# A change to a kernel

A Trainium2 kernel in raw Bass. Each change is traced through the code before it is run; then its result is given, and at the end why.

## The inputs

From the reference program:

~~~python
D_MODEL = 1024
BATCH = 1
SEQ = 256
DEPTH = 1
HEAD_DIM = 64
N_BRANCHES = 4
BRANCH_WIDTH = D_MODEL // 4
A_HEADS = BRANCH_WIDTH // HEAD_DIM
A_PATTERNS = ((128, 1), (512, 4), (2048, 16))
A_BLOCK = 128
B_HEADS = BRANCH_WIDTH // HEAD_DIM
B_LATENT = D_MODEL // 16
IDX_HEADS = 8
IDX_DIM = 32
TOPK_MAX = 256
TOPK_DIV = 4
Q_BLOCK = 128
C_HEADS = 4
C_KEY_DIM = 32
C_VAL_DIM = BRANCH_WIDTH // C_HEADS
C_GATE_RANK = 16
C_GATE_TAU = 16.0
C_CHUNK = 64
D_HEADS = 4
D_HEAD_SIZE = BRANCH_WIDTH // D_HEADS
D_DECAY_RANK = 16
D_ICLR_RANK = 16
D_GATE_RANK = 32
D_GN_EPS = 64e-5
D_IN_WIDTH = 3 * BRANCH_WIDTH + D_DECAY_RANK + D_ICLR_RANK + D_GATE_RANK
RPB_BUCKETS = 32
RPB_MAX_DIST = 2048
RPB_HEADS = A_HEADS + B_HEADS
MOE_GROUPS = 4
MOE_PER_GROUP = 8
MOE_EXPERTS = MOE_GROUPS * MOE_PER_GROUP
MOE_TOPK = 2
MOE_HIDDEN = 256
DN_ALPHA = (2 * DEPTH) ** 0.25
DN_BETA = (8 * DEPTH) ** -0.25
LN_EPS = 1e-5
IN_WIDTH = sum(w for _, w in IN_SPLITS)
DEPTH_2 = 2
GRID_W = 64
def setup_inputs(seed=0):
    out = dict(first_inputs(seed))
    for name, value in second_inputs(seed + 1).items():
        if name != "x":
            out[name + "_2"] = value
    return out
def setup_inputs(seed=0):
    import zlib
    import numpy as np
    out = dict(_drawn_inputs(seed))
    spreads = {}
    factors = {'b_kv_gain': 5.534,
     'c_a_up': 2.863,
     'c_norm_gain': 4.887,
     'd_w2': 4.626,
     'd_a0': 6.289,
     'd_k_k': 8.0,
     'd_k_a': 4.491,
     'd_gn_w': 6.473,
     'd_gn_b': 8.0,
     'ln_b': 3.063,
     'router_g_bias': 8.0,
     'router_e_bias': 7.97,
     'ctx_2': 5.646,
     'l0_q_gain_2': 8.0,
     'l0_k_gain_2': 8.0,
     'l0_rpb_2': 8.0,
     'l0_ln1_b_2': 2.796,
     'l0_conv_b_2': 8.0,
     'l0_ln2_b_2': 2.796,
     'l1_cq_gain_2': 8.0,
     'l1_ckv_gain_2': 8.0,
     'l1_w_uq_2': 5.625,
     'l1_ln1_b_2': 2.926,
     'l1_conv_b_2': 36.273,
     'l1_ln2_b_2': 2.868}
    for name, (base, spread) in spreads.items():
        noise = np.random.default_rng([zlib.crc32(name.encode()), seed]).standard_normal(out[name].shape)
        drawn = base * np.exp(spread * noise) if base else spread * noise
        out[name] = __import__('jax').numpy.asarray(drawn.astype(out[name].dtype))
    for name, factor in factors.items():
        out[name] = (out[name] * factor).astype(out[name].dtype)
    return out
~~~

## The kernel

This version passes the check below. Parts that the changes do not touch are left out, as marked.

~~~python
import math
from contextlib import ExitStack
import numpy as np
import concourse.bass as bass
from concourse import mybir
F32 = mybir.dt.float32
F32R = mybir.dt.float32r
ALU = mybir.AluOpType
ACT = mybir.ActivationFunctionType
AX = mybir.AxisListType
P = 128
D = 1024
# ... lines 13 to 19 stand in the diff
NP = 3
# ... lines 21 to 29 left out
ADA = 6 * D
CH = 64
NCH = S // CH
# ... lines 33 to 42 left out
IN_BLOCKS = ["iq0", "iq1", "ik", "iw", "ckv", "bq0", "bq1", "small", "dr0", "dr1", "dk0", "dk1", "dv0", "dv1",
             "cq", "ck", "cv0", "cv1", "cg0", "cg1", "aq0", "aq1", "ak0", "ak1", "av0", "av1"]
R_W, R_A, R_G, R_C = 0, 32, 64, 96
def stream_plan():
# ... lines 47 to 51 left out
    first, at = {}, 0
    for name, n in order:
# ... lines 54 to 60 stand in the diff
    for e in range(EXPERTS):
        tiles += [("gate", e), ("up", e)]
# ... lines 63 to 65 left out
def columns(items):
    at, out = 0, {}
# ... lines 68 to 86 left out
def build(nc, wall, consts, params, xin, ctxin, rpb_pad, out, upto=99):
    first, n_tiles, stage_tiles = stream_plan()
    split_order = [first[st] + n for st in SPLIT for n in range(stage_tiles[st])]
    split_at = {t: i for i, t in enumerate(split_order)}
# ... lines 91 to 93 left out
    def run_end(t):
        while t < n_tiles and (t in split_at) == ((t - 1) in split_at or t == 0):
            t += 1
        return t
    with ExitStack() as ctx:
        def sb(name, shape, dtype=F32):
            return ctx.enter_context(nc.sbuf_tensor(name, shape, dtype))
        def as_f32r(name, cols):
            return nc.alloc_sbuf_tensor_at(name, [P, cols], F32R, offset=nc.sbuf_base - 4 * cols)
        sems = {}
        def sem(name):
            if name not in sems:
                sems[name] = ctx.enter_context(nc.semaphore(name))
            return sems[name]
        ring = sb("ring", [P, RING, TILE])
        w_hi = sb("w_hi", [P, SPLIT_RING, TILE], F32R)
        w_lo = sb("w_lo", [P, SPLIT_RING, TILE], F32R)
# ... lines 111 to 116 stand in the diff
        SC1 = sb("SC1", [P, 2, 2, 8, 2])
        SV = sb("SV", [P, 96])
        arena_n = 17472
        AR = sb("AR", [P, arena_n])
        ARR = as_f32r("AR_f32r", arena_n)
        ada_mat = sb("ada_mat", [P, 2, P])
        ps = [ctx.enter_context(nc.psum_tensor(f"bank{b}", [P, 512], F32))[:, :] for b in range(NBANK)]
        def c_(name):
            o, n = CONST[name]
            return con[:, o:o + n]
        def p_(name):
            o, n = PARAM[name]
            return par[:, o:o + n]
        class Arena:
            def __init__(self, region, size, start=0, region_f32r=None):
                self.region, self.size, self.at, self.region_f32r = region, size, start, region_f32r
            def take_f32r(self, *shape):
                return self.take(*shape, region=self.region_f32r)
            def take(self, *shape, region=None):
                n = int(np.prod(shape))
                a = (self.region if region is None else region)[:, self.at:self.at + n]
                self.at += n
                assert self.at <= self.size, (self.at, self.size)
                if len(shape) == 1:
                    return a
                names = "abcde"[:len(shape)]
                return a.rearrange(f"p ({' '.join(names)}) -> p {' '.join(names)}",
                                   **{k: v for k, v in zip(names[1:], shape[1:])})
        Z = BIG[:, 0:4096]
        SQ = BIG[:, 4096:8192]
        HB = BIG[:, 8192:12288]
        X1 = XC[:, :, 0:S]
        a1 = Arena(AR, arena_n)
        F = {}
        for name, n in (("iq", 2), ("ik", 1), ("ckv", 1), ("bq", 2), ("cq", 1), ("ck", 1), ("cg", 2), ("aq", 2),
                        ("ak", 2)):
            F[name] = a1.take(n, S)
        cv = a1.take(2, 256)
        av = a1.take(2, 256)
        vb = a1.take(2, 256)
        iw = a1.take(2, 8)
        dS = a1.take(7, S)
        ysT = a1.take(4, 2, S)
        small_act = a1.take(S)
        rows8 = a1.take(512)
        DZ = {n: a1.take(2, S) for n in ("w", "a", "g")}
        c_z = a1.take(S)
        a1_common = a1.at
        dF = a1.take(7, S + 1)
        dF_end = a1.at
        bA = Arena(BIG, 12288)
# ... lines 168 to 171 left out
        rel = bA.take(2, 2, S)
        score = bA.take(2, S)
        work = bA.take(2, 2, S)
        top8 = bA.take(2, 8)
        selm = bA.take(2, S)
        cC = Arena(BIG, 12288)
        C = {n: cC.take(S) for n in ("zb", "ab", "ln", "la", "cum", "ec", "en", "ed", "qd", "ki", "kd")}
        c_kdt = cC.take(2, P)
        c_att = cC.take(4, 2, CH)
# ... lines 181 to 191 left out
        cU = Arena(AR, arena_n, a1_common)
        U = {n: dU.take(8, CH) for n in ("N", "A", "GRB", "GAK", "GRK", "Vt", "Bt", "Kt")}
        U |= {n: cU.take(8, CH) for n in ("D", "Dt", "D2", "D2t", "D4", "D4t", "Z", "W", "Lo")}
        U["D8"], U["D8t"] = U["D"], U["Dt"]
# ... lines 196 to 206 stand in the diff
            return z, sq
        lnst = sb("lnst", [P, 3, 512])
        aM = Arena(AR, arena_n, 0, ARR)
        gate_bc = aM.take(EXPERTS, S)
        m_sg = aM.take(2, 2, S)
        m_t = aM.take(2, 2, S)
        mh_hi = aM.take_f32r(2, 2, S)
# ... lines 214 to 250 left out
        yT1 = Z[:, 2048:4096].rearrange("p (k t) -> p k t", k=KC)
# ... lines 252 to 258 stand in the diff
        w_ready = [sem(f"weights_in_slot{s}") for s in range(RING)]
# ... lines 260 to 266 left out
        for br, (fq, fk, fv) in enumerate(((F["aq"], F["ak"], av), (F["bq"], None, vb))):
# ... lines 268 to 311 left out
        FAM2 = ["D2", "D2t", "Z1", "W1", "D4", "D4t", "Z2", "W2", "D8", "D8t", "Z3", "W3", "Pm", "Pt", "P2t", "Y1", "T"]
# ... lines 313 to 321 stand in the diff
        add(*att_order("att1", 16))
# ... lines 323 to 345 left out
        for half, chunks in enumerate((range(UP_A), range(UP_A, FF))):
# ... lines 347 to 355 left out
        for half, chunks in enumerate((range(UP_A), range(UP_A, FF))):
# ... lines 357 to 360 left out
        job, at, uses = {}, 0, [0] * NBANK
# ... lines 362 to 373 left out
        def bank(eng, name):
            b, use = job[name]
            eng.wait_ge(bank_ready[b], use)
            return ps[b]
# ... lines 378 to 380 left out
        def frees(ins, name):
            ins.then_inc(bank_free[job[name][0]], 1)
# ... lines 383 to 386 left out
        def _(sp):
            for t in range(RING):
                if t == 1:
                    sp.wait_ge(sem("x_in"), 16)
                sp.dma_start(ring[:, t, :], wall[t]).then_inc(w_ready[t], 16)
            t = RING
            while t < n_tiles:
# ... lines 394 to 398 left out
                if rounds > 1:
                    with sp.Fori(0, rounds) as r:
                        for q in range(RING):
                            sp.wait_ge(freed, r * RING + (place[old] + q + 1))
                            sp.dma_start(ring[:, (t + q) % RING, :], wall[r * RING + (t + q)])\
                                .then_inc(w_ready[(t + q) % RING], 16)
                    t += rounds * RING
                while t < end:
                    sp.wait_ge(freed, place[t - RING] + 1)
                    sp.dma_start(ring[:, t % RING, :], wall[t]).then_inc(w_ready[t % RING], 16)
                    t += 1
            for k in range(KC):
                sp.wait_ge(sem("result_chunks"), k + 1)
                sp.dma_start(out[k], X1[:, k, :]).then_inc(sem("stored"), 16)
# ... lines 413 to 419 stand in the diff
                gp_.dma_start(bass.AP(scr_t5.tensor, h * P * 512, [[P * 512, 1], [512, P], [1, 512]]),
                              rows8[h:h + 1, :].unsqueeze(1).broadcast_to([1, P, 512])).then_inc(sem("t5_rows"), 16)
            gp_.wait_ge(sem("t5_rows"), 16 * 8)
            for i in range(2):
                src = bass.AP(scr_t5.tensor, 255 - P * i, [[511, P], [P * 512, 8], [1, S]])
                gp_.dma_start(bias1[:, :, i, :], src).then_inc(sem("bias1"), 16)
            n = 0
            for l in range(2):
# ... lines 428 to 439 stand in the diff
            gp_.dma_start(gate_bc, bass.AP(scr_gate.tensor, 0, [[0, P], [S, EXPERTS], [1, S]])).then_inc(sem("gate_bc"), 16)
            gp_.wait_ge(sem("na_rows"), 16)
            gp_.wait_ge(sem("moe_hidden"), EXPERTS)
            for h in range(8):
                for i in range(2):
                    for r in range(2):
                        src = bass.AP(scr_na.tensor, h * CH * 896 + (3 - 2 * i - r) * P + 63,
                                      [[895, CH], [P, 4], [1, CH]])
                        dst = na_bias[64 * r:64 * r + 64, h, i, :].rearrange("p (a b) -> p a b", a=4)
                        gp_.dma_start(dst, src).then_inc(sem("na_bias"), 16)
        @block.tensor
        def _(pe):
            state = {"tile": None, "held": 1, "pending": None, "at": 0}
            def open_(name):
                b, use = job[name]
                while plan[state["at"]] in ("MOE", "BANK4"):
                    state["at"] += 1
                assert plan[state["at"]] == name, (plan[state["at"]], name)
                state["at"] += 1
                if use > 1:
                    pe.wait_ge(bank_free[b], use - 1)
                return ps[b]
            def mm(o, lhsT, rhs, start=True, stop=True, done=None, **kw):
                ins = nc.tensor.matmul(o, lhsT, rhs, start=start, stop=stop, **kw)
                note(ins, done)
# ... lines 465 to 470 left out
            def release():
                if state["held"]:
                    free = w_used if state["tile"] in split_at else w_free
                    more = 0
                    if state["pending"] is not None:
                        assert state["pending"][0] is free
                        more = state["pending"][1]
                    state["pending"] = (free, state["held"] + more)
                    state["held"] = 0
            def tile(stage, n):
                t = first[stage] + n
                if t != state["tile"]:
# ... lines 483 to 485 left out
                    if t in split_at:
                        pe.wait_ge(w_split, split_at[t] + 1)
                    else:
                        pe.wait_ge(w_ready[t % RING], 16 * (t // RING + 1))
# ... lines 490 to 492 left out
                return ring[:, t % RING, :]
            def hold(stage, n0, n):
# ... lines 495 to 504 stand in the diff
                    if n == 2 and done is not None:
                        ins.then_inc(done, 1)
                    elif n == 0:
                        note(ins, None)
            def split_product(o, w, blk, x_hi, x_lo, start, stop, done=None, **kw):
                cs = slice(blk * P, (blk + 1) * P)
                split_sum(o, (w[0][:, cs], w[1][:, cs]), (x_hi, x_lo), start, stop, done, **kw)
            def split_linear(name, stage, n0, nk, x, o, each=None):
                for k in range(nk):
                    if each is not None:
                        pe.wait_ge(each[0], each[1] + k + 1)
                    w = tile(stage, (n0 + k) // BLOCKS)
                    split_product(o, w, (n0 + k) % BLOCKS, x[0][:, k, :], x[1][:, k, :], k == 0, k == nk - 1,
                                  bank_ready[job[name][0]] if k == nk - 1 else None)
            def wblk(stage, n):
                return tile(stage, n // BLOCKS)[:, (n % BLOCKS) * P:(n % BLOCKS + 1) * P]
            def linear(name, stage, n0, nk, x, o=None, done=True):
                b = open_(name) if o is None else o
                for k in range(nk):
                    mm(b, wblk(stage, n0 + k), x(k), k == 0, k == nk - 1, name if done and k == nk - 1 else None)
            def transpose(o, i, ident, done=None):
                note(nc.tensor.transpose(o, i, ident), done)
            ident = c_("ident")
            def attention(st, specs, before, ukv=None):
                for item in att_order(st, len(specs)):
                    if item[0] == "kT":
                        h = item[1]
                        b = open_(item)
                        for k in range(2):
                            mm(b[0:64, :], ukv[2 + k][:, h * 64:h * 64 + 64],
                               ckv1[:, k, :], k == 0, k == 1, item if k == 1 else None)
                        continue
                    _, what, i = item
                    s = specs[i]
                    b = open_(item)
                    nk = s["nk"]
# ... lines 541 to 556 left out
            def norm_sums(which, n):
                z, sq = ln_bufs(n)
                release()
                for what, src in (("mean", z), ("var", sq)):
                    b = open_((what, which))
                    for k in range(KC):
# ... lines 563 to 592 stand in the diff
                    r = slice(32 * q, 32 * q + 32)
                    for m in range(2):
                        mm(b[:, m * S:(m + 1) * S], F["iq"][r, m, i * P:(i + 1) * P], F["ik"][r, 0, :],
                           done=("ix", i, q) if m else None)
            pe.wait_ge(sem("small_act"), 4)
            for name, r0, k in (("dw", R_W, 16), ("da", R_A, 16), ("dg", R_G, 32)):
                b = open_(name)
                for m in range(2):
                    mm(b[:, m * S:(m + 1) * S], p_("lora")[r0:r0 + k, m * P:(m + 1) * P], small_act[r0:r0 + k, :],
                       done=name if m else None)
# ... lines 603 to 617 stand in the diff
            attention("att1", att1, lambda i: None)
# ... lines 619 to 724 left out
            for name, src, s_ in (("bonus", bn, "d_bonus_in"), ("ymean", yT, "d_y"), ("yvar", DD["t"], "d_ysq")):
                b = open_(name)
                pe.wait_ge(sem(s_), 1)
# ... lines 728 to 755 stand in the diff
            for t in range(2):
# ... lines 757 to 828 left out
                    w = tile("l0in", n)
# ... lines 830 to 841 left out
                w = tile("l0in", 14 + k // 2)
# ... lines 843 to 917 left out
                evacuated(pe, ("kT", i // 2))
# ... lines 919 to 924 stand in the diff
                b = open_(("l1out", m))
                linear(("l1out", m), "l1out", m * KC, KC, lambda k: yT1[:, k, :], b[:, 0:S])
# ... lines 927 to 930 left out
        def _(act):
            seq = [0]
            chain = sem("act_seq")
            def step(ins, name=None):
                if name is None:
                    seq[0] += 1
                    ins.then_inc(chain, 1)
                    act.wait_ge(chain, seq[0])
                else:
                    counts[name] = counts.get(name, 0) + 1
                    ins.then_inc(sem(name), 1)
                    act.wait_ge(sem(name), counts[name])
            counts = {}
            def tell(ins, name):
                counts[name] = counts.get(name, 0) + 1
                ins.then_inc(sem(name), 1)
            f = nc.scalar.activation
# ... lines 948 to 954 stand in the diff
                    if i >= SPLIT_RING:
                        act.wait_ge(w_used, i - SPLIT_RING + 1)
                    f(w_hi[:, i % SPLIT_RING, :], ring[:, t % RING, :], ACT.Copy).then_inc(w_high, 1)
                fed[0] = max(fed[0], upto_)
            def attention(st, specs, Pb, PT, L):
                n = len(specs)
                for i in range(n + NP):
                    if i < n:
# ... lines 963 to 965 left out
                        if i >= NP:
                            b, use = job[(st, "T", i - NP)]
                            act.wait_ge(bank_ready[b], use)
# ... lines 969 to 1007 left out
            act.dma_start(X1, xin.rearrange("k p t -> p k t")).then_inc(sem("x_in"), 16)
# ... lines 1009 to 1017 stand in the diff
                for nm in ("iq", "bq", "cg", "aq", "ak"):
# ... lines 1019 to 1039 stand in the diff
                    if n >= 2:
                        act.wait_ge(sem("rel_used"), n - 1)
                    else:
                        act.wait_ge(sem("ckv_normed"), 1)
# ... lines 1044 to 1056 left out
            frees(f(DZ["g"], bank(act, "dg").rearrange("p (a b) -> p a b", a=2), ACT.Copy), "dg")
            frees(f(c_z, bank(act, "ca")[:, 0:S], ACT.Copy), "ca")
# ... lines 1059 to 1069 stand in the diff
            if upto <= 1:
# ... lines 1071 to 1128 left out
            for m in range(KC):
# ... lines 1130 to 1137 stand in the diff
                act.wait_ge(sem("ln_out"), k + 1)
                tell(f(mx_hi[:, k, :], X1[:, k, :], ACT.Copy), "x_high")
            def highs(c, n, r=None):
                for i in range(c, c + n):
                    need = 16 * ((moe0 + i) // RING + 1)
                    act.wait_ge(w_ready[(moe0 + i) % RING], need if r is None else r * (16 * 12 // RING) + need)
                    q = split0 + i
                    if q >= SPLIT_RING:
                        act.wait_ge(w_used, q - SPLIT_RING + 1 if r is None else r * 12 + (q - SPLIT_RING + 1))
                    f(w_hi[:, q % SPLIT_RING, :], ring[:, (moe0 + i) % RING, :], ACT.Copy).then_inc(w_high, 1)
# ... lines 1148 to 1300 left out
        def _(dve):
# ... lines 1302 to 1306 left out
            def low(i, t, r_need):
                dve.wait_ge(w_high, r_need)
                V.tensor_tensor(w_lo[:, i % SPLIT_RING, :], ring[:, t % RING, :],
# ... lines 1310 to 1316 stand in the diff
            def rest(o, x, high):
                return V.tensor_tensor(o, x, high.bitcast(F32), ALU.subtract)
            def step(ins, name=None):
                if name is None:
                    seq[0] += 1
                    ins.then_inc(chain, 1)
                    dve.wait_ge(chain, seq[0])
                else:
                    counts[name] = counts.get(name, 0) + 1
                    ins.then_inc(sem(name), 1)
                    dve.wait_ge(sem(name), counts[name])
            def tell(ins, name):
                counts[name] = counts.get(name, 0) + 1
                ins.then_inc(sem(name), 1)
            def attention(st, specs, Pb, L):
                n = len(specs)
                for i in range(n + NP + 1):
                    if st == "att3" and i % 2 == 0 and i < n:
                        h = i // 2
                        b = bank(dve, ("kT", h))
                        if h >= 2:
                            dve.wait_ge(bank_ready[job[(st, "S", i - 3)][0]], job[(st, "S", i - 3)][1])
# ... lines 1339 to 1374 left out
                        tell(V.tensor_scalar(Pb[:, j % NP, 0:s["nk"]], Pb[:, j % NP, 0:s["nk"]], rd, None, ALU.mult),
                             "att_probs")
            def counts_exp(specs, i):
                return sum(s["bias"] is not None for s in specs[:i + 1])
            def layer_norm(which, n, eps, then=None):
# ... lines 1380 to 1397 left out
                if then is not None:
# ... lines 1399 to 1406 stand in the diff
            evacuated(dve, "ckvms")
            step(V.tensor_copy(SV[0:1, 46:47], rel[0:1, 0, 0, 0:1]), "ckv_ms")
            dve.wait_ge(sem("ckv_rms"), 1)
# ... lines 1410 to 1421 stand in the diff
            evacuated(dve, ("in", 3))
# ... lines 1423 to 1442 left out
                step(V.tensor_scalar(selm[:, i, :], work[:, i, 0, :], -2e38, NEG, ALU.is_gt, ALU.mult))
# ... lines 1444 to 1449 stand in the diff
            evacuated(dve, "ca")
# ... lines 1451 to 1526 left out
            for fam, mask in masks.items():
                for p in range(2):
                    r = slice(64 * p, 64 * p + 64)
                    frees(V.tensor_tensor(U[fam][r, :, :], bank(dve, (fam, p))[r, :].rearrange("p (a b) -> p a b", a=8),
                                          bc(c_(mask)[r, :], 8), ALU.mult), (fam, p))
# ... lines 1532 to 1538 stand in the diff
            step(V.tensor_tensor(U["Z"], U["D"], bc(c_("eye64"), 8), ALU.add), "d_split")
# ... lines 1540 to 1602 left out
            step(V.tensor_copy(SV[0:1, 52:53], ysT[0:1, 0, 0, 0:1]), "ys_ready")
            step(V.tensor_copy(SV[0:1, 53:54], ysT[0:1, 1, 0, 0:1]), "ys_ready")
            if upto <= 3:
                return
            for l in range(2):
# ... lines 1608 to 1612 left out
                evacuated(dve, ("adaT", l))
# ... lines 1614 to 1622 stand in the diff
                for half in range(2):
                    evacuated(dve, ("br", m, half))
                step(V.tensor_tensor(tmpm[:, m % 2, 0, :, :], tmpm[:, m % 2, 0, :, :], tmpm[:, m % 2, 1, :, :], ALU.add),
# ... lines 1626 to 1632 stand in the diff
                evacuated(dve, ("out1", m))
# ... lines 1634 to 1744 left out
            dve.wait_ge(sem("ctx_in"), 16)
# ... lines 1746 to 1890 left out
    half = np.arange(P) // 64
# ... lines 1892 to 1941 left out
def lay_out(v):
    f32 = np.float32
    def blocks(w, order="mk"):
        kk, mm = w.shape
        b = w.reshape(kk // P, P, mm // P, P)
        b = b.transpose(2, 0, 1, 3) if order == "mk" else b.transpose(0, 2, 1, 3)
        return b.reshape(-1, P, P)
    def tiles(bl):
        n = -(-len(bl) // BLOCKS)
        if len(bl) < n * BLOCKS:
            bl = np.concatenate([bl, np.zeros((n * BLOCKS - len(bl), P, P), f32)])
        return bl.reshape(n, BLOCKS, P, P).transpose(0, 2, 1, 3).reshape(n, P, TILE)
    wi = v["w_in"][0]
    def cols(name, a=0, b=None):
        o = IN_OFF[name]
        return wi[:, o + a:o + (b if b is not None else dict(IN_NAMES)[name])]
# ... lines 1958 to 1963 left out
    iwp[:, 0:8] = cols("b_iw")
# ... lines 1965 to 1971 stand in the diff
    br = np.stack([blocks(v["w_branch"][0, n]).reshape(KC, 2, P, P) for n in range(4)])
# ... lines 1973 to 1976 left out
    moe = {"gate": v["moe_w_gate"][0], "up": v["moe_w_up"][0], "down": v["moe_w_down"][0]}
# ... lines 1978 to 2067 left out
~~~

## The check

Each version is built for the chip and then run in the instruction-level simulator with its race detector on. The run must end, and the outputs must be finite and agree with the reference within bounds. A version can fail by a data race, a semaphore race, a deadlock, NaN or inf, wrong values, a read of memory that it has not written, or a refusal by the build. The simulator fills memory that was never written with NaN and refuses most reads of bytes that still belong to an earlier tile. The race detector takes semaphore waits and drains, with what follows from them, as order. Queue order serves between TensorE's matmuls and transposes, except in the row-tile case below; on another engine it does not order a compute instruction's write after an earlier compute instruction's read, whatever the distance. It also counts as data races, when nothing orders them, two engines on one PSUM bank and 32-partition quadrant, reads included; two matmuls from different row tiles of one tiling mode into one bank and quadrant; and two Pool instructions in which different Q7 cores both read or both write the same 16 partitions, the cores being counted from each operand's start partition. A wait on an engine's compute instruction covers its earlier compute instructions. Most reads of SBUF or PSUM bytes last written under another tensor's name are refused, padding included.

## Change 1, to the kernel above

~~~diff
--- before.py
+++ after.py
@@ -13,7 +13,7 @@
 KC = D // P
 S = 256
 NBANK = 8
-RING = 6
+RING = 4
 SPLIT_RING = 3
 BLOCKS = 8
 TILE = BLOCKS * P
@@ -54,7 +54,7 @@
         first[name] = at
         at += n
     return first, at, dict(order)
-SPLIT = ("moe", "l0in", "l0upA", "l0downA", "l0upB", "l0downB", "l1in", "l1upA", "l1downA", "l1upB", "l1downB")
+SPLIT = ("in", "ada0", "ada1", "merge", "out", "moe", "l0in", "l0upA", "l0downA", "l0upB", "l0downB", "l1in", "l1upA", "l1downA", "l1upB", "l1downB")
 UP_A = HF + 1
 def moe_tiles():
     tiles = []
@@ -111,6 +111,9 @@
         con = sb("con", [P, NCONST])
         par = sb("par", [P, NPARAM])
         XC = sb("XC", [P, KC, 2 * S])
+        XCR = nc.alloc_sbuf_tensor_at("XC_f32r", [P, KC, 2 * S], F32R, offset=nc.sbuf_base - 4 * KC * 2 * S)
+        x_lo = sb("x_lo", [P, KC, S], F32R)
+        x_hi = XCR[:, :, S:2 * S]
         BIG = sb("BIG", [P, 3 * 4096])
         BIGR = as_f32r("BIG_f32r", 3 * 4096)
         MOD = sb("MOD", [P, 2, 48, 2])
@@ -196,11 +199,17 @@
         U["Pm"], U["Pt"], U["P2t"], U["Y1"], U["T"] = U["D2"], U["D2t"], U["D4"], U["D4t"], U["Lo"]
         x_u = cU.take(2, 2, CH)
         m_st = cU.take(5, 2, CH)
-        ada_rows = Arena(AR, arena_n, dF_end).take(4, 512)
+        aA = Arena(AR, arena_n, dF_end, ARR)
+        ada_rows = aA.take(4, 512)
+        cond_st = aA.take_f32r(KC, P)
+        ada_mat_lo = Arena(AR, arena_n, arena_n - 2 * P).take(2, P)
+        assert max(aA.at, cU.at) <= arena_n - 2 * P
         cM = Arena(AR, arena_n, a1_common)
         tmpm = cM.take(2, 2, 2, S)
         gates = cM.take(2, 4, S)
         mergedT = HB[:, 0:2048].rearrange("p (k t) -> p k t", k=KC)
+        mg_hi, mg_lo = [BIGR[:, o:o + 2048].rearrange("p (k t) -> p k t", k=KC) for o in (4096, 6144)]
+        ys_hi, ys_lo = [BIGR[:, o:o + 2048].rearrange("p (n k t) -> p n k t", n=4, k=2) for o in (0, 2048)]
         def ln_bufs(n):
             z = Z[:, 0:KC * n].rearrange("p (k t) -> p k t", k=KC)
             sq = SQ[:, 0:KC * n].rearrange("p (k t) -> p k t", k=KC)
@@ -252,7 +261,7 @@
         tq1 = SQ[:, 3072:4096].rearrange("p (a b) -> p a b", a=2)
         scr_t5 = nc.dram_tensor("t5_rows", [8, P, 512], F32, kind="Internal").ap()
         scr_na = nc.dram_tensor("na_rows", [8, CH, 896], F32, kind="Internal").ap()
-        scr_ada = nc.dram_tensor("ada_results", [2, 2, ADA], F32, kind="Internal").ap()
+        scr_ada = nc.dram_tensor("ada_results", [2, 4, ADA], F32, kind="Internal").ap()
         scr_gate = nc.dram_tensor("gate_rows", [EXPERTS, S], F32, kind="Internal").ap()
         bank_ready = [sem(f"bank_ready{b}") for b in range(NBANK)]
         bank_free = [sem(f"bank_free{b}") for b in range(NBANK)]
@@ -313,9 +322,10 @@
         plan = []
         def add(*names):
             plan.extend(names)
-        add(*[("in", b) for b in range(26)])
+        add(*[("in", b) for b in range(11)], "ckvms")
+        add(*[("in", b) for b in range(11, 16)], "vb")
+        add(*[("in", b) for b in range(16, 26)])
         add("t5")
-        add("ckvms", "vb")
         add(*[("ix", i, b) for i in range(2) for b in range(4)])
         add("dw", "da", "dg", "ca")
         add(*[("ada", l, g, q) for l in range(2) for g in range(ADA // 1024) for q in range(2)])
@@ -413,7 +423,7 @@
             sp.wait_ge(sem("stored"), 16 * KC)
         @block.gpsimd
         def _(gp_):
-            gp_.wait_ge(sem("ctx_in"), 16)
+            gp_.wait_ge(w_ready[3], 16)
             gp_.dma_start(scr_na, bass.AP(rpb_pad.tensor, 0, [[896, 8], [0, CH], [1, 896]])).then_inc(sem("na_rows"), 16)
             gp_.wait_ge(sem("t5_row_ready"), 1)
             for h in range(8):
@@ -428,12 +438,15 @@
                 for g in range(ADA // 512):
                     gp_.wait_ge(sem("ada_row"), n + 1)
                     n += 1
-                    gp_.dma_start(scr_ada[l, :, g * 512:(g + 1) * 512], ada_rows[0:2, g % 4, :])\
+                    gp_.dma_start(scr_ada[l, :, g * 512:(g + 1) * 512], ada_rows[0:4, g % 4, :])\
                         .then_inc(sem(f"ada_row_stored{g % 4}"), 16)
                 for q in range(4):
                     gp_.wait_ge(sem(f"ada_row_stored{q}"), 16 * 3 * (l + 1))
-                gp_.dma_start(ada_mat[0:96, l, :], scr_ada[l].rearrange("s (m p) -> (s m) p", p=P))\
-                    .then_inc(sem(f"ada_mat{l}"), 16)
+                for part, mat in enumerate((ada_mat, ada_mat_lo)):
+                    gp_.dma_start(mat[0:96, l, :], scr_ada[l, 2 * part:2 * part + 2].rearrange("s (m p) -> (s m) p", p=P))\
+                        .then_inc(sem(f"ada_mat{l}"), 16)
+            gp_.wait_ge(sem("merged"), KC)
+            gp_.dma_start(XC[:, :, S:2 * S], ctxin.rearrange("k p t -> p k t")).then_inc(sem("ctx_in"), 16)
             gp_.wait_ge(sem("gateT_ready"), 1)
             gp_.dma_start(scr_gate, gateT[0:EXPERTS, :]).then_inc(sem("gate_rows"), 16)
             gp_.wait_ge(sem("gate_rows"), 16)
@@ -495,10 +508,13 @@
                 ws = [tile(stage, n0)]
                 for q in range(1, n):
                     t = first[stage] + n0 + q
-                    pe.wait_ge(w_ready[t % RING], 16 * (t // RING + 1))
+                    if q < n - 1:
+                        pe.wait_ge(w_ready[t % RING], 16 * (t // RING + 1))
                     ws.append(ring[:, t % RING, :])
                 state["tile"], state["held"] = first[stage] + n0 + n - 1, n
                 return ws
+            def held_last():
+                pe.wait_ge(w_ready[state["tile"] % RING], 16 * (state["tile"] // RING + 1))
             def split_sum(o, a, b_, start, stop, done=None, **kw):
                 for n, (l, r) in enumerate(((a[0], b_[1]), (a[1], b_[0]), (a[0], b_[0]))):
                     ins = nc.tensor.matmul(o, l, r, start=start and n == 0, stop=stop and n == 2, **kw)
@@ -563,30 +579,43 @@
                         pe.wait_ge(sem(f"{what}_in"), nth(which) + k + 1)
                         mm(b[:, 0:n], c_("ones"), src[:, k, :], k == 0, k == KC - 1,
                            (what, which) if k == KC - 1 else None)
-            pe.wait_ge(sem("x_in"), 16)
             for n, name in enumerate(IN_BLOCKS):
-                if name in ("iw", "cv0", "cv1", "av0", "av1"):
-                    w = 8 if name == "iw" else P
+                if n == 11:
+                    pe.wait_ge(sem("params_in"), 16)
+                    pe.wait_ge(sem("consts_in"), 16)
+                    b = open_("ckvms")
+                    pe.wait_ge(sem("ckv_sq"), 1)
+                    mm(b[:, 0:S], c_("blockones"), rel[:, 0, 0, :], done="ckvms")
+                if n == 16:
+                    b = open_("vb")
+                    pe.wait_ge(sem("ckv_normed"), 1)
+                    for t in range(2):
+                        mm(b[:, t * 256:(t + 1) * 256], F["ckv"][0:64, 0, t * P:(t + 1) * P], p_("w_uv")[0:64, :],
+                           done="vb" if t else None)
+                if name == "iw":
                     b = open_(("in", n))
+                    w = tile("in", n)
                     for t in range(2):
+                        ts = slice(t * P, (t + 1) * P)
                         for k in range(KC):
-                            mm(b[:, t * w:(t + 1) * w], X1[:, k, t * P:(t + 1) * P], wblk("in", n * KC + k)[:, 0:w],
-                               k == 0, k == KC - 1, ("in", n) if t == 1 and k == KC - 1 else None)
-                else:
-                    b = open_(("in", n))
-                    linear(("in", n), "in", n * KC, KC, lambda k: X1[:, k, :], b[:, 0:S])
-            pe.wait_ge(sem("params_in"), 16)
-            pe.wait_ge(sem("consts_in"), 16)
+                            cs = slice(k * P, k * P + 8)
+                            split_sum(b[:, t * 8:(t + 1) * 8], (x_hi[:, k, ts], x_lo[:, k, ts]), (w[0][:, cs], w[1][:, cs]),
+                                      k == 0, k == KC - 1,
+                                      bank_ready[job[("in", n)][0]] if t == 1 and k == KC - 1 else None)
+                elif name in ("cv0", "av0"):
+                    bs = [open_(("in", n + t)) for t in range(2)]
+                    for k in range(KC):
+                        w = tile("in", n + k // 4)
+                        cs = slice((k % 4) * S, (k % 4 + 1) * S)
+                        for t in range(2):
+                            ts = slice(t * P, (t + 1) * P)
+                            split_sum(bs[t][:, 0:S], (x_hi[:, k, ts], x_lo[:, k, ts]), (w[0][:, cs], w[1][:, cs]),
+                                      k == 0, k == KC - 1, bank_ready[job[("in", n + t)][0]] if k == KC - 1 else None)
+                elif name not in ("cv1", "av1"):
+                    split_linear(("in", n), "in", n * KC, KC, (x_hi, x_lo), open_(("in", n))[:, 0:S],
+                                 None if n else (sem("x_in_split"), 0))
             b = open_("t5")
             mm(b[0:8, :], p_("rpb_rows")[0:34, :], c_("buckets")[0:34, :], done="t5")
-            b = open_("ckvms")
-            pe.wait_ge(sem("ckv_sq"), 1)
-            mm(b[:, 0:S], c_("blockones"), rel[:, 0, 0, :], done="ckvms")
-            b = open_("vb")
-            pe.wait_ge(sem("ckv_normed"), 1)
-            for t in range(2):
-                mm(b[:, t * 256:(t + 1) * 256], F["ckv"][0:64, 0, t * P:(t + 1) * P], p_("w_uv")[0:64, :],
-                   done="vb" if t else None)
             for i in range(2):
                 for q in range(4):
                     b = open_(("ix", i, q))
@@ -603,15 +632,17 @@
             b = open_("ca")
             mm(b[:, 0:S], p_("lora")[R_C:R_C + 16, 0:P], small_act[R_C:R_C + 16, :], done="ca",
                tile_position=(96, 0))
-            pe.wait_ge(sem("cond_silu"), 1)
-            cond = p_("cond").rearrange("p (k s) -> p k s", k=KC)
+            pe.wait_ge(sem("cond_split"), 1)
             for l in range(2):
                 for g in range(ADA // 1024):
                     bs = [open_(("ada", l, g, q)) for q in range(2)]
                     for k in range(KC):
+                        w = tile(f"ada{l}", g * KC + k)
                         for q in range(2):
-                            mm(bs[q][0:2, :], cond[:, k, :], tile(f"ada{l}", g * KC + k)[:, q * 512:(q + 1) * 512],
-                               k == 0, k == KC - 1, ("ada", l, g, q) if k == KC - 1 else None)
+                            cs = slice(q * 512, (q + 1) * 512)
+                            mm(bs[q], cond_st[:, k, :], w[1][:, cs], k == 0, False)
+                            mm(bs[q], cond_st[:, k, :], w[0][:, cs], False, k == KC - 1,
+                               ("ada", l, g, q) if k == KC - 1 else None)
             for i in (24, 25):
                 evacuated(pe, ("in", i))
             evacuated(pe, "vb")
@@ -728,28 +759,34 @@
                 mm(b, c_("blockones"), src.rearrange("p a b -> p (a b)"), done=name)
             for l in range(2):
                 b = open_(("adaT", l))
-                pe.wait_ge(sem(f"ada_mat{l}"), 16)
-                transpose(b[:, 0:96], ada_mat[0:96, l, :], ident[0:96, 0:96], ("adaT", l))
+                pe.wait_ge(sem(f"ada_mat{l}"), 32)
+                mm(b[:, 0:96], ada_mat_lo[0:96, l, :], ident[0:96, 0:96], True, False)
+                mm(b[:, 0:96], ada_mat[0:96, l, :], ident[0:96, 0:96], False, True, ("adaT", l))
             if upto <= 3:
                 return
-            pe.wait_ge(sem("ys_ready"), 4)
             for m in range(KC):
                 for half in range(2):
                     b = open_(("gt", m, half))
                     for n in (2 * half, 2 * half + 1):
+                        w = tile("merge", m * 5 + n)
                         for k in range(KC):
-                            mm(b[:, (n % 2) * S:(n % 2 + 1) * S], wblk("merge", m * 40 + n * KC + k), X1[:, k, :],
-                               k == 0, k == KC - 1, ("gt", m, half) if n % 2 and k == KC - 1 else None)
+                            split_product(b[:, (n % 2) * S:(n % 2 + 1) * S], w, k, x_hi[:, k, :], x_lo[:, k, :], k == 0,
+                                          k == KC - 1,
+                                          bank_ready[job[("gt", m, half)][0]] if n % 2 and k == KC - 1 else None)
                 for half in range(2):
                     b = open_(("br", m, half))
+                    w = tile("merge", m * 5 + 4)
                     for n in (2 * half, 2 * half + 1):
+                        if m == 0:
+                            pe.wait_ge(sem("ys_split"), n + 1)
                         for k in range(2):
-                            mm(b[:, (n % 2) * S:(n % 2 + 1) * S], wblk("merge", m * 40 + 32 + n * 2 + k),
-                               ysT[:, n, k, :], k == 0, k == 1, ("br", m, half) if n % 2 and k == 1 else None)
-            pe.wait_ge(sem("merged"), KC)
+                            split_product(b[:, (n % 2) * S:(n % 2 + 1) * S], w, n * 2 + k, ys_hi[:, n, k, :],
+                                          ys_lo[:, n, k, :], k == 0, k == 1,
+                                          bank_ready[job[("br", m, half)][0]] if n % 2 and k == 1 else None)
             for m in range(KC):
                 b = open_(("out1", m))
-                linear(("out1", m), "out", m * KC, KC, lambda k: mergedT[:, k, :], b[:, 0:S])
+                split_linear(("out1", m), "out", m * KC, KC, (mg_hi, mg_lo), b[:, 0:S],
+                             None if m else (sem("merged_split"), 0))
             norm_sums("a", S)
             pe.wait_ge(sem("ln_out"), KC)
             router = p_("router").rearrange("p (k n) -> p k n", k=KC)
@@ -919,6 +956,7 @@
             for hf in range(2):
                 for t in range(4):
                     evacuated(pe, ("v1", t, hf))
+            held_last()
             attention("att3", att3, before3, ukv)
             evacuated(pe, ("att3", "O", 31))
             for m in range(KC):
@@ -948,7 +986,7 @@
             fed = [0]
             def feed(stage, n):
                 t = first[stage] + n
-                upto_ = split_at[min(t + SPLIT_RING, run_end(t + 1)) - 1] + 1
+                upto_ = split_at[min(t + SPLIT_RING, run_end(t + 1 if t >= 0 else 1)) - 1] + 1
                 for i in range(fed[0], upto_):
                     t = split_order[i]
                     act.wait_ge(w_ready[t % RING], 16 * (t // RING + 1))
@@ -1009,9 +1047,6 @@
             act.wait_ge(w_ready[3], 16)
             act.dma_start(par[:, :], params).then_inc(sem("params_in"), 16)
             act.dma_start(con[:, :], consts).then_inc(sem("consts_in"), 16)
-            act.dma_start(XC[:, :, S:2 * S], ctxin.rearrange("k p t -> p k t")).then_inc(sem("ctx_in"), 16)
-            act.wait_ge(sem("params_in"), 16)
-            tell(f(p_("cond"), p_("cond"), ACT.Silu), "cond_silu")
             dst = {"ik": F["ik"][:, 0, :], "ckv": F["ckv"][:, 0, :], "cq": F["cq"][:, 0, :], "ck": F["ck"][:, 0, :],
                    "small": dF[:, 0, 1:]}
             for m in range(2):
@@ -1019,21 +1054,34 @@
                     dst[f"{nm}{m}"] = F[nm][:, m, :]
                 for q, nm in enumerate(("dr", "dk", "dv")):
                     dst[f"{nm}{m}"] = dF[:, 1 + 2 * q + m, 1:]
+            for k in range(KC):
+                if k == 0:
+                    act.wait_ge(sem("x_in"), 16)
+                tell(f(x_hi[:, k, :], X1[:, k, :], ACT.Copy), "x_in_high")
+                if k < 3:
+                    feed("in", k - 2)
             for n, name in enumerate(IN_BLOCKS):
+                if n == 8:
+                    act.wait_ge(sem("params_in"), 16)
+                    tell(f(p_("cond"), p_("cond"), ACT.Silu), "cond_silu")
+                    act.wait_ge(sem("cond_silu"), 1)
+                    act.wait_ge(sem("cond_zero"), 1)
+                    tell(f(cond_st[:, :, 0:2], p_("cond").rearrange("p (k s) -> p k s", k=KC), ACT.Copy), "cond_high")
+                if n == 12:
+                    act.wait_ge(sem("ckv_ms"), 1)
+                    tell(f(rel[:, 0, 1, :], rel[:, 0, 0, :], ACT.Sqrt), "ckv_rms")
+                if n == 17:
+                    frees(f(vb, bank(act, "vb").rearrange("p (a b) -> p a b", a=2), ACT.Copy), "vb")
+                feed("in", n)
                 b = bank(act, ("in", n))
                 if name == "iw":
                     o, src = iw[:, :, :], b[:, 0:16].rearrange("p (a b) -> p a b", a=2)
                 elif name[:2] in ("cv", "av"):
-                    m = int(name[2])
-                    o = (cv if name[0] == "c" else av)[:, :, m * P:(m + 1) * P]
-                    src = b[:, 0:S].rearrange("p (a b) -> p a b", a=2)
+                    o, src = (cv if name[0] == "c" else av)[:, int(name[2]), :], b[:, 0:S]
                 else:
                     o, src = dst[name], b[:, 0:S]
                 scale = HEAD_SCALE if name[:2] in ("aq", "bq") else 1.0
                 frees(f(o, src, ACT.Silu if name[:2] == "cg" else ACT.Copy, scale=scale), ("in", n))
-            act.wait_ge(sem("ckv_ms"), 1)
-            tell(f(rel[:, 0, 1, :], rel[:, 0, 0, :], ACT.Sqrt), "ckv_rms")
-            frees(f(vb, bank(act, "vb").rearrange("p (a b) -> p a b", a=2), ACT.Copy), "vb")
             for i in range(2):
                 for q in range(4):
                     n = 4 * i + q
@@ -1059,11 +1107,12 @@
             for l in range(2):
                 for g in range(ADA // 512):
                     name = ("ada", l, g // 2, g % 2)
+                    feed(f"ada{l}", g // 2 * KC + KC - 1)
                     b = bank(act, name)
                     n = (l * (ADA // 512) + g) // 4
                     if n:
                         act.wait_ge(sem(f"ada_row_stored{g % 4}"), 16 * n)
-                    frees(f(ada_rows[0:2, g % 4, :], b[0:2, :], ACT.Copy), name)
+                    frees(f(ada_rows[0:4, g % 4, :], b[0:4, :], ACT.Copy), name)
                     evacuated(act, name)
                     tell(f(SV[0:1, 41:42], ada_rows[0:1, g % 4, 0:1], ACT.Copy), "ada_row")
             attention("att1", att1, att1_P, att1_PT, att1_L)
@@ -1130,8 +1179,21 @@
                 if m >= 2:
                     act.wait_ge(sem("gates_used"), m - 1)
                 for half in range(2):
+                    feed("merge", m * 5 + 2 * half + 1)
                     frees(f(gates[:, m % 2, 2 * half:2 * half + 2, :],
                             bank(act, ("gt", m, half)).rearrange("p (a b) -> p a b", a=2), ACT.Sigmoid), ("gt", m, half))
+                if m == 0:
+                    act.wait_ge(sem("ys_ready"), 4)
+                    for n in range(4):
+                        tell(f(ys_hi[:, n, :, :], ysT[:, n, :, :], ACT.Copy), "ys_high")
+                else:
+                    act.wait_ge(sem("merged"), m)
+                    tell(f(mg_hi[:, m - 1, :], mergedT[:, m - 1, :], ACT.Copy), "merged_high")
+            feed("out", 0)
+            act.wait_ge(sem("merged"), KC)
+            tell(f(mg_hi[:, KC - 1, :], mergedT[:, KC - 1, :], ACT.Copy), "merged_high")
+            for m in range(KC):
+                feed("out", m)
             layer_norm("a", S, "ln1g", "ln1b", lambda k: X1[:, k, :])
             feed("moe", 0)
             for k in range(KC):
@@ -1310,7 +1372,7 @@
                                 w_hi[:, i % SPLIT_RING, :].bitcast(F32), ALU.subtract).then_inc(w_split, 1)
             def feed(stage, n):
                 t = first[stage] + n
-                upto_ = split_at[min(t + SPLIT_RING, run_end(t + 1)) - 1] + 1
+                upto_ = split_at[min(t + SPLIT_RING, run_end(t + 1 if t >= 0 else 1)) - 1] + 1
                 for i in range(fed[0], upto_):
                     low(i, split_order[i], i + 1)
                 fed[0] = max(fed[0], upto_)
@@ -1399,8 +1461,20 @@
                     then(KC - 1)
                     then(KC)
             step(V.memset(dF[:, :, 0:1], 0.0), "d_pad")
+            step(V.memset(cond_st.bitcast(F32), 0.0), "cond_zero")
+            for k in range(KC):
+                dve.wait_ge(sem("x_in_high"), k + 1)
+                tell(rest(x_lo[:, k, :], X1[:, k, :], x_hi[:, k, :]), "x_in_split")
+                if k < 3:
+                    feed("in", k - 2)
+            feed("in", 4)
             evacuated(dve, ("in", 4))
             tell(V.tensor_tensor(rel[:, 0, 0, :], F["ckv"][:, 0, :], F["ckv"][:, 0, :], ALU.mult), "ckv_sq")
+            feed("in", 8)
+            dve.wait_ge(sem("cond_high"), 1)
+            tell(rest(cond_st[:, :, 2:4], p_("cond").rearrange("p (k s) -> p k s", k=KC), cond_st[:, :, 0:2]),
+                 "cond_split")
+            feed("in", 11)
             b = bank(dve, "ckvms")
             ins = V.tensor_scalar(rel[:, 0, 0, :], b[:, 0:S], 1.0 / 64, 1e-6, ALU.mult, ALU.add)
             frees(ins, "ckvms")
@@ -1410,12 +1484,14 @@
             step(V.reciprocal(rel[:, 0, 1, :], rel[:, 0, 1, :]))
             step(V.scalar_tensor_tensor(F["ckv"][:, 0, :], F["ckv"][:, 0, :], p_("kv_gain"), rel[:, 0, 1, :],
                                         ALU.mult, ALU.mult), "ckv_normed")
+            feed("in", 13)
             for n in range(7, 14):
                 evacuated(dve, ("in", n))
             step(V.tensor_tensor(dS, dF[:, :, 0:S], dF[:, :, 1:S + 1], ALU.subtract))
             for n in range(7):
                 step(V.scalar_tensor_tensor(dS[:, n, :], dS[:, n, :], p_("d_mu")[:, n:n + 1], dF[:, n, 1:S + 1],
                                             ALU.mult, ALU.add), "d_shifted")
+            feed("in", 25)
             frees(V.tensor_copy(rows8[0:8, :], bank(dve, "t5")[0:8, :]), "t5")
             evacuated(dve, "t5")
             step(V.tensor_copy(SV[0:1, 45:46], rows8[0:1, 0:1]), "t5_row_ready")
@@ -1444,6 +1520,7 @@
             dve.wait_ge(sem("bias1"), 32)
             for i in range(2):
                 step(V.tensor_tensor(bias1[:, 4:8, i, :], bias1[:, 4:8, i, :], bc(selm[:, i, :], 4), ALU.add))
+            feed("ada1", stage_tiles["ada1"] - 1)
             attention("att1", att1, att1_P, att1_L)
             if upto <= 1:
                 return
@@ -1532,7 +1609,7 @@
             for fam in ("N", "A"):
                 for p in range(2):
                     evacuated(dve, (fam, p))
-            dve.wait_ge(sem("ada_mat1"), 16)
+            dve.wait_ge(sem("ada_mat1"), 32)
             step(V.tensor_tensor(U["D"], U["N"], bc(c_("diag16"), 8), ALU.mult), "d_split")
             step(V.tensor_tensor(U["Dt"], U["A"], bc(c_("diag16"), 8), ALU.mult), "d_split")
             step(V.tensor_tensor(U["Lo"], U["N"], U["D"], ALU.subtract), "d_split")
@@ -1614,9 +1691,21 @@
                 for q, g in enumerate((8, 32)):
                     step(V.tensor_scalar(SC1[:, l, q, :, :], MOD[:, l, g:g + 8, :], 1.0, None, ALU.add), "mods")
             z, _ = ln_bufs(S)
+            def merged_low(m):
+                dve.wait_ge(sem("merged_high"), m + 1)
+                tell(rest(mg_lo[:, m, :], mergedT[:, m, :], mg_hi[:, m, :]), "merged_split")
             for m in range(KC):
                 for half in range(2):
+                    feed("merge", m * 5 + 2 * half + 1)
                     evacuated(dve, ("gt", m, half))
+                    if half == 0 and m:
+                        merged_low(m - 1)
+                if m == 0:
+                    for n in range(4):
+                        dve.wait_ge(sem("ys_high"), n + 1)
+                        tell(rest(ys_lo[:, n, :, :], ysT[:, n, :, :], ys_hi[:, n, :, :]), "ys_split")
+                feed("merge", m * 5 + 4)
+                for half in range(2):
                     b = bank(dve, ("br", m, half)).rearrange(flat2, a=2)
                     frees(V.tensor_tensor(tmpm[:, m % 2, half, :, :], b, gates[:, m % 2, 2 * half:2 * half + 2, :],
                                           ALU.mult), ("br", m, half))
@@ -1626,7 +1715,9 @@
                      "gates_used")
                 step(V.tensor_tensor(mergedT[:, m, :], tmpm[:, m % 2, 0, 0, :], tmpm[:, m % 2, 0, 1, :], ALU.add),
                      "merged")
+            merged_low(KC - 1)
             for m in range(KC):
+                feed("out", m)
                 b = bank(dve, ("out1", m))
                 frees(V.scalar_tensor_tensor(z[:, m, :], X1[:, m, :], ALPHA1, b[:, 0:S], ALU.mult, ALU.add),
                       ("out1", m))
@@ -1965,7 +2056,11 @@
     w1 = np.concatenate([cols("b_iq"), np.tile(cols("b_ik"), (1, 4)), iwp, np.tile(cols("b_ckv"), (1, 2)),
                          cols("b_q"), small, cols("d", 0, 768), cols("c_q"), cols("c_k"), cols("c_v"), cols("c_g"),
                          cols("a_q"), cols("a_k"), cols("a_v")], 1)
-    parts = [tiles(blocks(w1))]
+    w1 = tiles(blocks(w1))
+    for name in ("c_v", "a_v"):
+        n = IN_BLOCKS.index(name[0] + "v0")
+        w1[n:n + 2] = cols(name).reshape(2, 4, P, 256).transpose(0, 2, 1, 3).reshape(2, P, TILE)
+    parts = [w1]
     for l in range(2):
         parts.append(v[f"l{l}_w_ada_2"].reshape(KC, P, ADA // 1024, 1024).transpose(2, 0, 1, 3).reshape(-1, P, TILE))
     gt = blocks(cols("gate")).reshape(4, KC, KC, P, P)
~~~

### Trace

1. Hunks in diff order.
- RING goes 6 to 4. SPLIT gains in, ada0, ada1, merge and out.
- XCR aliases XC. x_lo is new, and x_hi is the context half of XC.
- cond_st, ada_mat_lo, mg_hi/lo and ys_hi/lo are views in AR and BIG. scr_ada gets four rows.
- The plan moves ckvms and vb among the `in` jobs.
- Pool waits w_ready[3], makes two ada_mat DMAs and loads ctx late.
- hold skips its last wait, and held_last is added.
- PE uses split products for in, ada, merge and out. adaT becomes two matmuls.
- feed accepts negative tiles. ACT and DVE gain feeds, high parts and low parts.
- The host lays out cv and av tiles by K.

2. Space. ring loses 2 × 1024 × 4 = 8192 bytes per partition, and x_lo adds 8 × 256 × 4 = 8192. Net growth is zero. XCR is taken directly after XC at `nc.sbuf_base - 4 * KC * 2 * S`, the same form as as_f32r.

3. AR offsets. The a1 takes sum to 11536 (a1_common), and dF adds 1799, so dF_end is 13335. ada_rows ends at 15383 and cond_st at 16407. cU is 11536 + 4608 + 256 + 640 = 17040. ada_mat_lo starts at 17216, so the assertion holds. cond_st overlaps W, Lo, x_u and the start of m_st. Are those written while PE still reads cond_st? PE runs att1 after ada, and the DVE attention waits on att1 results. A wait on a later PE instruction covers the ada matmuls, so DVE work after att1 is ordered. D and Lo also follow `ada_mat1` at 32.

4. First trips. ACT starts the X1 DMA, and SP waits for x_in only at t == 1. ACT waits w_ready[3] (tile 3), then x_in, so there is no cycle. feed("in", -2) gives min(1, run_end(1)) - 1 = 0, so one tile is fed; k = 1 and 2 feed tiles 1 and 2. DVE mirrors this behind w_high. PE waits x_in_split k+1, told after DVE waited x_in_high. x_hi is written and read under XC_f32r.

5. A middle trip, n = 11. ACT's feed reaches tile 13 and needs w_used ≥ 11, so tile 10 must be released. That release rides on tile 11's first matmul, which needs w_split 12. ACT fed high 11 at n = 9, and DVE's feed("in", 11) makes low 11 first. Before it PE needs ckv_sq, which DVE told before feed 8. ACT at n = 12 waits ckv_ms: DVE leaves feed 11 once ACT has fed 13, then evacuates ckvms. DVE's feed 13 covers tile 15, and evacuations 7 to 13 then complete. vb needs ckv_normed, already told. At n = 17 ACT evacuates vb, which PE issued before tile 16. No cycle.

6. The cv and av shapes. The host makes tile k//4 with 256 columns per k, and PE reads `(k % 4) * S`. Each bank holds 128 tokens by 256 channels. ACT writes `[:, int(name[2]), :]`, the token chunk. Tile and job orders match the plan (16, 17 and 24, 25).

7. Conditioning. DVE clears all of cond_st, ACT writes columns 0:2 after cond_zero, DVE writes 2:4 after cond_high, and PE waits cond_split. All 128 columns are initialised. Rows 0:2 are the high part times both weight parts, rows 2:4 the low part. The two adaT matmuls sum them through the identity, after both DMAs (32).

8. Ada feeding. ACT feeds g//2 × 8 + 7, plus two tiles. DVE feeds ada, all but its first two tiles, only after selection and bias1. Do those DVE steps need ACT's ada loop? The ix, dw and ca evacuations precede it, and Pool makes bias1 before its ada rows. Both feeds end at the same tile, two past ada1 if merge follows.

9. The removed `pe.wait_ge(sem("ys_ready"), 4)`. ACT now writes gates (AR 13584 to 15632) before its own ys_ready wait, over D4, D4t, Z and W. Is the solver still using them? gt matmuls follow `yvar`, whose wait is on d_ysq. The d_ysq name places it after the solve; its producer is in left-out lines. By that reading DVE's family reads come before it and PE's are earlier in PE order. The ys_hi write itself does stand behind ys_ready 4.

10. Merge trips. At m = 0, feeds 1 and 3 reach merge tile 5. PE's br waits ys_split, which needs ys_high, and that needs only ys_ready and gt. DVE's feed 4 needs high 6, which ACT gives at m = 1, half 0; it needs merge tile 3 released, which the first br matmul does. ACT at the end of m = 1 waits merged 1, told by DVE at m = 0. merged_low(0) waits merged_high 1 while PE runs on tiles 7 and 8, already split by feed 6. At m = 7, DVE's feed 39 needs out tiles 0 and 1. ACT's feed("out", 0) stands before its wait for merged 8, and its third tile needs one out matmul, for which merged_split 1 suffices. The counts close.

11. The late ctx DMA writes over x_hi. It waits merged ≥ 8, which follows the last br matmuls, and those follow every gt read. DVE waits ctx_in before its use.

12. BIG reuse. z (0:2048) covers ys_hi, but DVE writes it after an out1 bank wait, later than every br matmul. mg_hi (4096:6144) is exactly sq for n = S. Can a square land while PE runs out1 m = 7? ACT's feed("out", 7) proves only that tile 6 is used. If sq is taken from uncentred z, that is a race. If it is taken after the mean, norm_sums' mean matmuls follow all of out1 and order it. The writer of sq is in left-out lines, so this stays open; the separate mean then var order in norm_sums fits centred squares.

13. Ring of four under hold. With four held tiles the last slot is the preceding tile's, whose release rides on the next matmul. Waiting for the last tile inside hold would be circular. The skipped wait and `held_last()` before att3 answer that, since kT reads ukv[3]. The v1 uses are left out. MoE rounds are 12 tiles, divisible by 4 and 3, and the count 16 × 12 // 4 = 48 is integral.

14. Weighing. No printed line gives a certain failure. The riskiest new access is the sq write over mg_hi, closed only if the variance pass follows the mean; next is gates without ys_ready, which the `d_ysq` wait before yvar closes. The forecast is a pass, with the hidden sq writer as the main doubt and a data race as the alternative.

Verdict before the run: it passes the check (chance of passing: 66 in 100).

### Result

The version deadlocked.

~~~text
DeadlockException: Deadlock detected!
simulate(): machine quiescent with 9 timeline(s) still parked — deadlock:
  Core 0: PE waits for SP, SP waits for PE.
  The program has branches, so an instruction said to be still to come may never run.
  Core 0: PE is stuck at I-8811 (EventSemaphore, just before kernel.py:476): weights_in_slot3 (Sem119) is 1904 and must be >= 1920. SP I-227 (DMACopy, kernel.py:413) adds 16 on each pass of its loop, and SP is stuck in that loop at I-18135; 2 more instructions would add to it.
  Core 0: SP is stuck at I-18135 (FusedRegOps, just before kernel.py:413): ring_slots_freed (Sem120) is 20 and must be >= 21. PE I-8812 (Matmult, kernel.py:476) would add 4, but comes 1 instruction after I-8811, where PE is stuck; 8 more instructions would add to it.
  Core 0: DVE is stuck at I-17384 (TensorScalarPtr, kernel.py:1877): bank_free7 (Sem115) is 87 and must be >= 88. ACT I-13365 (Activation, kernel.py:1292) would add 1, but ACT is stuck at it; 8 more instructions would add to it.
  Core 0: ACT is stuck at I-13365 (Activation, kernel.py:1292): bank_ready7 (Sem107) is 87 and must be >= 88. PE I-8819 (Matmult, kernel.py:476) would add 1, but comes 8 instructions after I-8811, where PE is stuck; 8 more instructions would add to it.
  Core 0: P
~~~

## Trying a fix

PE waits for `weights_in_slot3` at 1920, which is pass 120 of slot 3, hence tile 479. SP waits for `ring_slots_freed` at 21 and sees 20. The next matmul, I-8812, would add 4. It opens eight matmuls that end at I-8819, likely `linear` of `l1out`, m == 0. Its tile follows the four held `ukv` tiles, 475 to 478, which fill the ring now that `RING = 4`. `release` only makes their four counts pending, and they ride on a matmul behind the wait for the fifth tile. Six slots left room; `held_last()` cures only the entry. The message is cut after the ACT line. As `release` leaves them pending until a matmul carries them, the counts need a matmul after the last held read but before that wait. The opened `l1out` bank gives a place that avoids the left-out lines.

~~~diff
--- before.py
+++ after.py
@@ -962,4 +962,7 @@
             for m in range(KC):
                 b = open_(("l1out", m))
+                if m == 0:
+                    release()
+                    mm(b[:, 0:P], c_("ones"), c_("ones"))
                 linear(("l1out", m), "l1out", m * KC, KC, lambda k: yT1[:, k, :], b[:, 0:S])
             norm_sums("e", S)
~~~

The added matmul needs no ring tile, carries the four counts and completes after all earlier held reads, so SP reaches 24 and loads tile 479. It has no bank signal; the first `l1out` product starts afresh in the same bank, and TensorE queue order separates the two writes. No space or bank count changes. The left-out start of `tile` should find nothing held and add no second count. Wrong values or a late fault hidden by the deadlock remain the main doubt. Chance of passing: 83 in 100.

The patched version passed the check.

The pass confirms that freeing the held tiles before the wait for the next tile ends the deadlock, and that no later fault was hidden; the patched version was not run on a chip. The patch cures the fault with one matmul whose product is never used. It frees the tiles only after att3. A `release()` after the last kT matmul could let SP refill during att3. That `tile` finds nothing held was a guess at left-out lines.

## Why change 1 failed

The rule comes from the code's ring arithmetic, and both runs, in which r equals n, agree with it: with r slots and n tiles held, the next tile can load before any held tile is released only if r is greater than n. Here n is 4. In the kernel before the change `RING = 6` left two slots outside the hold, so the counts could ride on the first matmul after the wait.

A chip would hang too (not run): the waits are unsatisfiable on any timing, which the Trainium skill's debugging page names as a cause of hangs.

The trace in hindsight. Step 13 stood at the right place and closed it too early. It said the release of the preceding tile "rides on the next matmul" and that "The skipped wait and `held_last()` before att3 answer that". That covers getting into the hold, where the fourth tile needs the slot of the tile before. It never asked how the kernel gets out: the tile after the hold needs the slot of the first held tile.

The printed code pointed to it. `state["tile"], state["held"] = first[stage] + n0 + n - 1, n` keeps all the held tiles, kT reads `ukv[2 + k]`, and after att3 comes `linear(("l1out", m), "l1out", m * KC, KC, ...`. Its `tile` waits for `w_ready[t % RING]` before any matmul of that `linear` can carry the pending release.

Step 14's "No printed line gives a certain failure" passed over these lines. Its alternative, a race of sq against mg_hi, did not occur: the patched version passed with those accesses unchanged.

To carry over. When a ring is cut to the number of tiles held at once, trace the first tile after the hold as well as the last one in it: if the release rides on an instruction behind that tile's wait, the ring can never advance.
